# A change to a kernel

A Trainium2 kernel in raw Bass. Each change is traced through the code before it is run; then its result is given, and at the end why.

## The inputs

From the reference program:

~~~python
D_MODEL = 1024
BATCH = 1
SEQ = 256
DEPTH = 2
GRID_W = 64
CTX_LEN = 256
N_MIXERS = 2
MIXER_ATTN = 0
MIXER_POOL = 1
N_HEADS = 8
HEAD_DIM = 64
V_DIM = 2 * HEAD_DIM
QK_WIDTH = N_HEADS * 2 * HEAD_DIM
V_WIDTH = N_HEADS * V_DIM
ROPE_BASE = 10000.0
ROPE_PAIRS_PER_AXIS = HEAD_DIM // 4
POOL_WINDOWS = (2, 4, 8, 16)
N_POOL_GROUPS = len(POOL_WINDOWS)
POOL_GROUP = D_MODEL // N_POOL_GROUPS
D_FF = -(-8 * D_MODEL // (3 * 256)) * 256
Q_BLOCK = 128
ALPHA = (2.0 * DEPTH) ** 0.25
BETA = (8.0 * DEPTH) ** -0.25
LN_EPS = 1e-5
N_MOD = 6
N_ATTN_LAYERS = (DEPTH + 1) // 2
N_POOL_LAYERS = DEPTH // 2
DEPTH_2 = 1
PLE_DIM = 256
GLA_HEADS = 4
GLA_DK = D_MODEL // 8
GLA_DV = D_MODEL // 4
GLA_GATE_RANK = 16
GLA_GATE_TAU = 16.0
GLA_CHUNK = 64
MOBA_HEADS = 8
MOBA_DH = D_MODEL // 8
MOBA_BLOCK = 256
MOBA_TOPK = 3
MOBA_QCHUNK = 32
D_FF_2 = 4 * D_MODEL
EPS = 1e-6
N_IN = sum(IN_SPLITS)
_drawn_inputs = setup_inputs
def setup_inputs(seed=0):
    out = dict(first_inputs(seed))
    for name, value in second_inputs(seed + 1).items():
        if name != "x":
            out[name + "_2"] = value
    return out
def setup_inputs(seed=0):
    import zlib
    import numpy as np
    out = dict(_drawn_inputs(seed))
    spreads = {}
    factors = {'b_mod': 7.852,
     'attn_lambda': 8.0,
     'attn_subln_g': 8.0,
     'pool_scale': 8.0,
     'norm_mix_2': 3.105,
     'gla_gate_w2_2': 3.196,
     'gla_gate_b_2': 8.0,
     'gla_out_norm_2': 7.36,
     'moba_q_norm_2': 8.0,
     'moba_k_norm_2': 8.0,
     'norm_ple_2': 200.0,
     'norm_mlp_2': 8.0,
     'p_2': 6.368,
     'w_ple_gate_2': 8.0,
     'w_ple_2': 6.358}
    for name, (base, spread) in spreads.items():
        noise = np.random.default_rng([zlib.crc32(name.encode()), seed]).standard_normal(out[name].shape)
        drawn = base * np.exp(spread * noise) if base else spread * noise
        out[name] = __import__('jax').numpy.asarray(drawn.astype(out[name].dtype))
    for name, factor in factors.items():
        out[name] = (out[name] * factor).astype(out[name].dtype)
    return out
~~~

## The kernel

This version passes the check below. Parts that the changes do not touch are left out, as marked.

~~~python
# ... lines 1 to 3 stand in the diff
import concourse.bass as bass
from concourse import mybir
fp32 = mybir.dt.float32
f32r = mybir.dt.float32r
ALU = mybir.AluOpType
ACT = mybir.ActivationFunctionType
AXX = mybir.AxisListType.X
P = 128
D = 1024
KT = D // P
S = 256
TT = S // P
F1 = 2816
# ... lines 17 to 25 left out
CW = 512
LRP = 2 * GRANK
VEC_IN = 16 * (LRP // GRANK + 1)
RAW, WL, WS = 6, 12, 8
MQK = (0, 4, 1, 5, 2, 6, 3, 7)
MKEYS = (slice(0, P), slice(P, 3 * P))
SUBS = {}
# ... lines 33 to 36 left out
    SUBS[_name] = _n
    _n += _count
NSUB = _n
UNITS = {}
# ... lines 41 to 44 left out
    UNITS[_name] = _n
# ... lines 46 to 53 left out
NMOD0 = 4
VECS = [(0, 2), (0, 3), (0, 4), (0, 5), (1, 0), (1, 1), (1, 2), (1, 3), (1, 4), (1, 5)]
MT = 4
# ... lines 57 to 77 stand in the diff
    c = np.zeros((P, C_END), np.float32)
    p = np.arange(P)
    c[:, C_ID:C_ID + P] = np.eye(P)
# ... lines 81 to 83 left out
    row = np.repeat(np.arange(S // 64, dtype=np.float32), 64)
# ... lines 85 to 126 left out
def at_least(eng, sem, value):
    if isinstance(value, int) and value <= 0:
        return
    eng.wait_ge(sem, value)
def build(nc, a, cst_d, pool_d, out):
    ctx = ExitStack()
    with ctx:
        def sem(name):
            return ctx.enter_context(nc.semaphore(name))
        def sb(stack, name, shape, dt=fp32):
            return stack.enter_context(nc.sbuf_tensor(name, shape, dt))
# ... lines 138 to 145 left out
        cst = sb(ctx, "cst", [P, C_END + 8])
# ... lines 147 to 150 left out
        cols = sb(ctx, "cols", [P, 113])
# ... lines 152 to 154 left out
        ps = ctx.enter_context(nc.psum_tensor("ps", [P, 8, 512], fp32))
        ident = cst[:, C_ID:C_ID + P]
        sA = ExitStack()
        modraw = sb(sA, "modraw", [P, MT, D])
# ... lines 159 to 161 left out
        tf = sb(sTf, "tf", [P, 2, 512])
        sTf.close()
        offsets = sb(sA, "offsets", [P, D], f32r)
        tfrow = tf[:, :, :].rearrange("p a c -> p (a c)")
        ro = lnp[:, :, :].rearrange("p u (t c) -> p u t c", t=TT)
        xT = lnp[:, :, :].rearrange("p u (k s) -> p (u k) s", s=S)
        modrow = sb(sA, "modrow", [P, 512])
# ... lines 169 to 174 stand in the diff
        lamt = sb(sLam, "lamt", [P, 256])
        sLam.close()
        picks = sb(sA, "picks", [P, 256], f32r)
        lam2 = sb(sA, "lam2", [P, 8])
        subg = sb(sA, "subg", [P, 24])
        sG1 = ExitStack()
        g1b = sb(sG1, "g1b", [P, D])
        sG1.close()
        wPool1 = sb(sA, "wPool1", [P, D], f32r)
        g2b0 = sb(sA, "g2b0", [P, D])
        sAtt = ExitStack()
        v = sb(sAtt, "v", [P, 4, D])
        qT = sb(sAtt, "qT", [P, H, S])
        kT = sb(sAtt, "kT", [P, H, 512])
        sPrj = ExitStack()
# ... lines 190 to 196 stand in the diff
        am = sb(sCore, "am", [P, 2, 512])
# ... lines 198 to 201 left out
        sIni = ExitStack()
# ... lines 203 to 209 stand in the diff
        psb = sb(sPs, "psb", [P, D])
        sPs.close()
        wPool0 = sb(sL1, "wPool0", [P, D], f32r)
        sF = ExitStack()
        hH = sb(sF, "hH", [P, F1 // P, S], f32r)
        hL = sb(sF, "hL", [P, F1 // P, S], f32r)
# ... lines 216 to 280 left out
        acc_done, acc_out, mixed = sem("acc_done"), sem("acc_out"), sem("mixed")
        t_done, t_f, t_hi, t_lo = sem("t_done"), sem("t_f"), sem("t_hi"), sem("t_lo")
        x_in = [sem(f"x_in{i}") for i in range(NMOD0)]
        ctx_in, cols_in, cst_in, cst2_in = (sem(n) for n in ("ctx_in", "cols_in", "cst_in", "cst2_in"))
        tokens_in, c_hi, c_lo = sem("tokens_in"), sem("c_hi"), sem("c_lo")
        small_in, rot_done, zeros, xq_hi, xq_lo = (sem(n) for n in ("small_in", "rot_done", "zeros", "xq_hi", "xq_lo"))
# ... lines 287 to 296 stand in the diff
        o_sq, o_ss, o_sd, o_norm = sem("o_sq"), sem("o_ss"), sem("o_sd"), sem("o_norm")
        ln_in, ln_var, ln_sd, ln_x = sem("ln_in"), sem("ln_var"), sem("ln_sd"), sem("ln_x")
        ln_hat, lncol_ready, tile0_done, half_done = (sem(n) for n in ("ln_hat", "lncol_ready", "tile0_done", "half_done"))
        hat_half, x3_norm, x3_hi, x3_lo = (sem(n) for n in ("hat_half", "x3_norm", "x3_hi", "x3_lo"))
# ... lines 301 to 307 stand in the diff
        lrw_in, lr_hi, lr_lo, lr_done, lr_Tc = (sem(n) for n in ("lrw_in", "lr_hi", "lr_lo", "lr_done", "lr_Tc"))
# ... lines 309 to 326 left out
        def score_pair(r):
            b = 4 if r == 1 else 2 * ((r + 1) % 2)
            return ps[:, b:b + 2, :]
        def side(j):
            return ps[:, 6:8, :] if j == 0 else ps[:, 4:6, :]
        def pbank(j):
# ... lines 333 to 352 stand in the diff
        def _(sp):
            def piece(n, parts):
                slot = (n // 2) % RAW
                at_least(sp, w_used, n - WL + 2)
                for (lo, hi), src in parts:
                    shape = src.shape
                    dst = raw[:, slot, :].rearrange("p (k c) -> p k c", k=shape[1])[:, :, lo:hi]
                    sp.dma_start(dst, src).then_inc(w_raw[slot], 32 // len(parts))
# ... lines 361 to 365 left out
            def rows_of(n, w, k0, kn):
                for k in range(k0, k0 + kn, 2):
                    piece(n + k - k0, [((0, D), by_k(w)[:, k:k + 2, :])])
            for m in range(NMOD0):
                for h in range(2):
                    sp.dma_start(mod0[:, 2 * m + h, :], a["mod_first"][:, m, h, :]).then_inc(mod0_in[m], 16)
# ... lines 372 to 377 stand in the diff
                if c == 2:
                    sp.dma_start(cst[:, C_DIST:C_END], cst_d[:, C_DIST:C_END]).then_inc(cst2_in, 16)
                    sp.dma_start(x[:, :, :], a["x"].rearrange("b (t p) d -> p (b t) d", p=P)).then_inc(tokens_in, 16)
            rows_of(SUBS["wo"], a["attn_w_o"][0], 0, KT)
# ... lines 382 to 394 left out
            sp.wait_ge(w_used, SUBS["pool"] - WL + 2)
            sp.dma_start(raw[:, slot, :].rearrange("p (g c) -> p g c", g=8),
                         a["pool_w"][0].rearrange("g (k p) o -> p (g k) o", p=P)).then_inc(w_raw[slot], 32)
# ... lines 398 to 410 left out
            for i in range(4):
                t, lo = i // 2, i % 2 * CW
                sp.wait_ge(x_done, i + 1)
                sp.dma_start(out[0, t * P:(t + 1) * P, lo:lo + CW], x[:, t, lo:lo + CW]).then_inc(out_done, 16)
            sp.wait_ge(out_done, 16 * 4)
# ... lines 416 to 441 stand in the diff
                        vec_write(vec)
                    if n - 2 in WRITE_AT:
# ... lines 444 to 463 stand in the diff
                else:
                    pool.wait_ge(ln_x, TT * k)
                for j, w in enumerate((a["ln_g"], a["ln_b"])):
                    pool.dma_start(lnp[:, j, :], w[k // 2, k % 2:k % 2 + 1, :].to_broadcast([P, D])).then_inc(ln_in, 16)
            pool.wait_ge(mod_acc, NMOD0)
            pool.wait_ge(w_hi, 11)
# ... lines 470 to 482 stand in the diff
                    .then_inc(lrw_in, 16)
# ... lines 484 to 486 left out
            def link(ins):
                links[0] += 1
# ... lines 489 to 505 stand in the diff
            ln_load(2)
            pool.wait_ge(t_done, GROUPS["pool"] + 4)
            vec_load(IN_FF0)
            ln_load(3)
            vec_write(IN_FF0)
            pool.wait_ge(scr_in, 16 * written[0])
# ... lines 512 to 515 left out
            pool.dma_start(gbb[:, :], a["gla_gate_b_2"].to_broadcast([P, 512])).then_inc(vec_in, 16)
# ... lines 517 to 526 left out
        def _(act):
            links = [0]
            def link(ins):
                links[0] += 1
                ins.then_inc(act_self, 1)
                act.wait_ge(act_self, links[0])
# ... lines 533 to 590 left out
            nc.scalar.activation(cT[:, :, 0:2].rearrange("p k r -> p r k"),
                                 cols[:, 0:16].rearrange("p (r k) -> p r k", r=2), ACT.Silu).then_inc(cT_ready, 1)
            nc.scalar.activation(subg[:, 0:2], cols[:, 112:113].to_broadcast([P, 2]), ACT.Copy, scale=1.0 - LAM_INIT)\
                .then_inc(cT_ready, 1)
            def hi_x(c, shift, scale):
                act.wait_ge(x_in[c], 16)
                for k in range(2):
                    part_ = tf[:, c % 2, k * S:(k + 1) * S]
                    at_least(act, xq_lo, 2 * (c - 2) + k + 1)
                    link(nc.scalar.activation(part_, xT[:, 2 * c + k, :], ACT.Identity,
                                              bias=shift[:, k:k + 1], scale=scale[:, k:k + 1]))
                    nc.scalar.activation(aH[:, 2 * c + k, :], part_, ACT.Copy).then_inc(xq_hi, 1)
            def hi_ctx(j, shift, scale):
# ... lines 604 to 608 left out
                for k in range(2):
                    ins = nc.scalar.activation(tmp[:, k, :], ctxT[:, 2 * j + k, :], ACT.Identity,
                                               bias=shift[:, k:k + 1], scale=scale[:, k:k + 1])
# ... lines 612 to 614 left out
            for c in range(NMOD0):
# ... lines 616 to 618 left out
                adv(2 * c)
# ... lines 620 to 625 stand in the diff
            hi_ctx(0, *mc(0))
# ... lines 627 to 654 left out
            def exps(r):
# ... lines 656 to 658 left out
                for m in range(2):
                    ins = nc.scalar.activation(ex[:, r % 2, m, :], score_pair(r)[:, m, :], ACT.Exp,
                                               bias=stat[:, 8 * (r % 2) + m:8 * (r % 2) + m + 1],
# ... lines 662 to 778 left out
            def swiglu(layer):
                n, un, g = SUBS[f"in{layer}"], UNITS[f"in{layer}"], GROUPS[f"in{layer}"]
                def one(c):
# ... lines 782 to 795 left out
                    nc.scalar.activation(sil[:, c % 2, :, :], src, ACT.Silu).then_inc(silu_done, 1)
                    adv(n + 4 * c + WS + 3)
                def high(c):
# ... lines 799 to 802 left out
                    nc.scalar.activation(hH[:, 2 * c:2 * c + 2, :], hid[:, c % 2, :, :], ACT.Copy).then_inc(h_hi, 1)
# ... lines 804 to 808 left out
                for c in range(3, 11):
                    one(c)
                    high(c - 1)
                high(10)
                for k in range(F1 // P - WS):
# ... lines 814 to 819 stand in the diff
            swiglu(0)
            n = SUBS["pool"]
            for j in range(2):
                act.wait_ge(pool_w, j + 1)
# ... lines 824 to 839 left out
            def rms_tile(t, after, value):
                act.wait_ge(after, value)
                link(nc.scalar.activation(xn[:, t, :], x[:, t, :], ACT.Square, accum_out=stat[:, 56 + t:57 + t]))
                nc.scalar.activation(stat[:, 60 + t:61 + t], stat[:, 56 + t:57 + t], ACT.Sqrt, bias=eps[:, 1:2],
                                     scale=1.0 / D).then_inc(rms_sd, 1)
# ... lines 845 to 1031 left out
        def _(dve):
            links = [0]
            def link(ins):
                links[0] += 1
                ins.then_inc(dve_self, 1)
                dve.wait_ge(dve_self, links[0])
# ... lines 1038 to 1088 left out
            def mod_put(c):
                dve.wait_ge(mod_sel, c + 1)
                for w in range(2):
                    ins = V.scalar_tensor_tensor(
                        out=modcol[:, 0, w, 2 * c:2 * c + 2, :],
                        in0=ps[:, 7, 4 * w:4 * w + 4].rearrange("p (k r) -> p k r", r=2), scalar=float(w),
                        in1=bcol[:, 8 * w + 2 * c:8 * w + 2 * c + 2].unsqueeze(2).to_broadcast([P, 2, 2]),
                        op0=ALU.add, op1=ALU.add)
                ins.then_inc(mod_out, 1)
            steps = [0]
# ... lines 1099 to 1137 stand in the diff
            dve.wait_ge(cT_ready, 2)
            for c in range(NMOD0):
# ... lines 1140 to 1230 left out
            def put_o(q):
                link(V.reciprocal(einv[:, 4 * q:4 * q + 4], esum[:, 0, 4 * q:4 * q + 4]))
                dve.wait_ge(o_done, 4 * q + 4)
                V.tensor_tensor(ot[:, q // 2, (q % 2) * CW:(q % 2) * CW + CW].rearrange("p (h d) -> p h d", d=P),
                                ps[:, 6 + q % 2, :].rearrange("p (h d) -> p h d", d=P),
                                einv[:, 4 * q:4 * q + 4].unsqueeze(2).to_broadcast([P, 4, P]), ALU.mult).then_inc(o_out, 1)
            def square_sum(b):
                dve.wait_ge(o_sq, b + 1)
                V.tensor_reduce(stat[:, 16 + 4 * b:20 + 4 * b], tf[:, b % 2, :].rearrange("p (h d) -> p h d", d=P), AXX,
                                ALU.add).then_inc(o_ss, 1)
            def normed(t):
                o3 = ot[:, t, :].rearrange("p (h d) -> p h d", d=P)
                dve.wait_ge(o_sd, t + 1)
                link(V.reciprocal(stat[:, 16 + 8 * t:24 + 8 * t], stat[:, 32 + 8 * t:40 + 8 * t]))
                V.tensor_tensor(o3, o3, stat[:, 16 + 8 * t:24 + 8 * t].unsqueeze(2).to_broadcast([P, H, P]), ALU.mult)\
                    .then_inc(o_norm, 1)
            for r in range(16):
# ... lines 1248 to 1254 left out
                if r in (6, 10):
                    square_sum((r - 6) // 4)
                elif r == 15:
                    normed(0)
                    square_sum(2)
# ... lines 1260 to 1269 stand in the diff
            def lncol_of(k):
                gc = [gcol[:, 34 + 16 * k + 8 * j:42 + 16 * k + 8 * j] for j in range(2)]
                shift, scale = (modcol[:, k, which, :, 0:1].rearrange("p k r -> p (k r)") for which in (2, 3))
                V.tensor_tensor(lncol[:, k, 0, :], gc[0], scale, ALU.mult)
# ... lines 1274 to 1281 stand in the diff
            def finish(k):
                dve.wait_ge(ln_in, 32 * (k + 1))
                for t in range(TT):
                    link(V.tensor_tensor(x[:, t, :], x[:, t, :], lnp[:, 0, :], ALU.mult))
                    V.tensor_tensor(x[:, t, :], x[:, t, :], lnp[:, 1, :], ALU.add).then_inc(ln_x, 1)
            def ln(k, stage, gate_, name, n):
# ... lines 1288 to 1290 left out
                for t in range(TT):
                    if t == 1:
                        lo_t(name, 0, norm=norm)
                    if t == 0:
                        dve.wait_ge(vec_in_place[IN_FF0 if k else 0], 16)
# ... lines 1296 to 1329 left out
            def ln_pool():
# ... lines 1331 to 1385 left out
                def hidden(t, cols):
                    V.scalar_tensor_tensor(out=hm[:, t, cols], in0=hm[:, t, cols], scalar=stat[:, 54 + t:55 + t],
                                           in1=sh1b[:, cols], op0=ALU.mult, op1=ALU.add).then_inc(pool_h, 1)
# ... lines 1389 to 1396 left out
                def low_x3(t, j, q):
# ... lines 1398 to 1403 left out
                    cols = slice(t * P, (t + 1) * P)
                    V.tensor_tensor(aL[:, k0:k0 + 2, cols], tf[:, g % 2, 2 * q * P:2 * q * P + 2 * P].rearrange("p (k s) -> p k s", k=2),
                                    aH[:, k0:k0 + 2, cols].bitcast(fp32), ALU.subtract).then_inc(x3_lo if q == 0 else t_lo, 1)
# ... lines 1407 to 1412 stand in the diff
                centred(0, full)
# ... lines 1414 to 1421 left out
                link(centred(1, halves[1]))
# ... lines 1423 to 1429 stand in the diff
                dve.wait_ge(pool_h, 1)
                affine(0)
                scaled(0)
                dve.wait_ge(ln_x, TT + 1)
# ... lines 1434 to 1440 stand in the diff
                hat(0, halves[1], ln_hat)
# ... lines 1442 to 1446 left out
                dve.wait_ge(pool_h, TT + 1)
# ... lines 1448 to 1462 left out
            def swiglu(layer):
# ... lines 1464 to 1471 left out
                def beside(c, j):
                    if layer == 0:
                        if j == 0 and c in FF0_PUT:
                            vec_put(FF0_PUT[c])
                        if c >= 1 and (c, j) != (10, 2):
                            vec_steps(1)
                        if j == 2 and c in (3, 5, 7):
                            vec_steps(1)
                        elif (c, j) == (9, 2):
                            dve.wait_ge(ln_in, 64)
                            dve.wait_ge(vec_in_place[5], 16)
                            link(V.tensor_tensor(tfrow, lnp[:, 1, :], sc1b[:, :], ALU.mult))
# ... lines 1484 to 1521 left out
                dve.wait_ge(t_done, GROUPS[("x1", "x3")[layer]] + 4)
# ... lines 1523 to 1530 left out
                for k in range(F1 // P - WS):
# ... lines 1532 to 1534 left out
                    if layer == 0:
# ... lines 1536 to 1540 left out
                        if k == 0:
# ... lines 1542 to 1548 stand in the diff
                            vec_put(7)
                        if k < 12:
                            vec_steps(1)
                        elif k == 12:
                            dve.wait_ge(pscale_in, 16)
# ... lines 1554 to 1559 stand in the diff
                        adv(SUBS["pool"] + j)
            def gated(j):
# ... lines 1562 to 1566 left out
                V.tensor_tensor(w, w, gate_.to_broadcast([P, 2, 2, 256]), ALU.mult).then_inc(pool_w, 1)
# ... lines 1568 to 1574 left out
            def rms(k, name, stage, following):
                gain = gcol[:, 8 * k:8 * k + 8]
                n = SUBS[following]
                for t in range(TT):
# ... lines 1579 to 1584 left out
                    V.tensor_tensor(xt, pair(UNITS[stage] + t), xt, ALU.add).then_inc(acc_out, 1)
# ... lines 1586 to 1797 left out
            for i in range(4):
                t, b = i // 2, i % 2
                columns = slice(b * CW, (b + 1) * CW)
# ... lines 1801 to 1807 left out
                V.tensor_tensor(x[:, t, columns], x[:, t, columns], gt, ALU.add).then_inc(x_done, 1)
        @block.tensor
        def _(pe):
            T = nc.tensor
# ... lines 1812 to 1817 left out
            def chunk_mm(n, units, acts, t_need=None, after_sub=None):
                for s in range(4):
# ... lines 1820 to 1822 left out
                    for un, (xh, xl) in zip(units, acts):
                        if s == 0:
# ... lines 1825 to 1832 stand in the diff
                                ins = columns_T(n + s, un, xh, xl, k)
# ... lines 1834 to 1842 left out
            def columns_T(n, un, x_h, x_l, k):
                for b in range(4):
                    dst = pair(un)[:, b // 2, (b % 2) * S:(b % 2) * S + S]
# ... lines 1846 to 1950 left out
            def idle_mm(count, bank=7):
                for _ in range(count):
                    T.matmul(ps[:, bank, :], hH[:, 0, 0:P], hH[:, 2:4, :], start=True, stop=True)
# ... lines 1954 to 1986 left out
            def tile_ready(name, src, cond, value, t=1):
                def go():
                    pe.wait_ge(cond, value)
                    tile_groups(name, src, t)
                return go
# ... lines 1992 to 1998 left out
            def mod_select(c):
                pe.wait_ge(mod_row, c + 1)
                if c:
                    pe.wait_ge(mod_out, c)
                for k in range(4):
# ... lines 2004 to 2023 stand in the diff
            pe.wait_ge(zeros, 1)
# ... lines 2025 to 2080 left out
            for c in range(2, 6):
                def beside(sub, c=c):
                    if (c, sub) == (3, 1):
# ... lines 2084 to 2091 stand in the diff
                        heads(1)
                    elif c in (3, 4) and sub == 2:
                        heads(2 * c - 3)
                    elif (c, sub) == (5, 1):
                        scores(0)
                        scores(1)
                un = UNITS["k"] + 2 * (c - 2)
                chunk_mm(n + 4 * c, [un, un + 1], [C, X], c_lo if c == 2 else None, beside)
            def values(r):
# ... lines 2101 to 2104 left out
                elif r in (8, 12):
                    pe.wait_ge(o_out, r // 4 - 1)
                o = ps[:, 6 + (r // 4) % 2, (r % 4) * P:(r % 4) * P + P]
                for k in range(4):
# ... lines 2109 to 2117 stand in the diff
                if r >= 1:
                    values(r - 1)
                pe.wait_ge(mixed, r + 1)
# ... lines 2121 to 2139 stand in the diff
                    pe.wait_ge(acc_out, un + c + 1)
                    group(g + c, [hid[:, c, t, k * P:(k + 1) * P] for k in range(2) for t in range(TT)])
                first_mm(n, un, name, tile_ready(name, x, ln_hat, 2) if layer == 0 else lambda: x3_groups(1))
                hid_group(0)
                for c in range(2, 11):
                    if layer == 0:
                        chunk_mm_T(n + 4 * c, un + c, aH, aL)
                    else:
# ... lines 2148 to 2169 stand in the diff
                        at_least(pe, t_lo, GROUPS["pool"])
                    elif j == 2:
                        idle_mm(2, 3)
                        pe.wait_ge(pool_h, TT + 1)
# ... lines 2174 to 2177 left out
                    if t == 1:
# ... lines 2179 to 2190 stand in the diff
                pe.wait_ge(acc_out, un + t - 1)
                for b in range(2):
                    T.matmul(pair(un + t)[:, b, :], pick, ab[:, b * CW:(b + 1) * CW], start=True, stop=False,
# ... lines 2194 to 2212 left out
            def x3_groups(t):
                for j in range(2):
                    if j == 0:
                        pe.wait_ge(hat_half, t + 1)
                    else:
                        pe.wait_ge(ln_hat, TT + t + 1)
# ... lines 2219 to 2381 left out
            rows_mm(SUBS["bra"], UNITS["bra"], oaH, oaL, KT, None,
                    hooks={(3, 0): lambda: moba(0), (4, 0): lambda: moba(1), (5, 0): lambda: moba(2),
# ... lines 2384 to 2386 left out
            rows_mm(SUBS["brb"], UNITS["brb"], aH, aL, KT, GROUPS["ob"],
                    hooks={(2, 0): ob_last, (4, 1): tile_ready("y", xn, oa_ready, 2, 0)})
            rows_mm(SUBS["wo2"], UNITS["wo2"], aH, aL, KT, GROUPS["y"],
                    hooks={(3, 0): tile_ready("y", xn, oa_ready, 3), (6, 1): tile_ready("rms1", xn, xn_ready, TT + 1, 0)})
# ... lines 2391 to 2401 left out
            rows_mm(SUBS["down"], UNITS["down"], uH, uL, F2 // P, hidden="up", lead=2,
                    hooks={(30, 1): tile_ready("rms2", xn, xn_ready, 2 * TT + 1, 0)})
# ... lines 2404 to 2406 left out
            rows_mm(SUBS["pg"], UNITS["pg"], aH, aL, KT, GROUPS["rms2"],
# ... lines 2408 to 2414 stand in the diff
    def columns(v):
        return np.asarray(v).reshape(-1, P).T
# ... lines 2417 to 2423 stand in the diff
                                            "moba_q_norm_2")]
        + [columns(v[k]) for k in (0, 2, 3) for v in (g, b)], axis=1)
    first = np.asarray(inputs["w_mod"])[0, :, 0:2 * D].reshape(2, 4, P, 2, NMOD0, 256)
# ... lines 2427 to 2446 left out
~~~

## The check

Each version is built for the chip and then run in the instruction-level simulator with its race detector on. The run must end, and the outputs must be finite and agree with the reference within bounds. A version can fail by a data race, a semaphore race, a deadlock, NaN or inf, wrong values, a read of memory that it has not written, or a refusal by the build. The simulator fills memory that was never written with NaN and refuses most reads of bytes that still belong to an earlier tile.

## Change 1, to the kernel above

~~~diff
--- before.py
+++ after.py
@@ -1,3 +1,4 @@
+import itertools
 import math
 from contextlib import ExitStack
 import numpy as np
@@ -57,21 +58,12 @@
 WHICH = {3: 2, 4: 3}
 IN_QKV, IN_FF0, IN_FF1 = 3, 9, 10
 QKV_STEPS = {(c, j): ((2, 2, 1, 2), (2, 1, 1, 1), (2, 2, 2, 1), (1, 2, 2, 0))[c - 2][j] for c in range(2, 6) for j in range(4)}
-QKV_SELECT = {(3, 2): 0}
 QKV_PUT = {(3, 2): 0}
 QKV_BANK = (0, 2, 6, 0, 2, 6, 0, 2, 6, 0)
 QKV_FREE = (0, 0, 0, 1, 2, 3, 4, 5, 6, 7)
-TOTAL_BANK = {8: 0}
-TOTAL_AFTER = {2: 1}
-LATE_TOTALS = {14: 1, 16: 2}
-QUARTERED = (0, 1, 2, 3, 4, 5, 6, 7, 9)
-QUARTER_SLOT = {0: 1, 1: 1, 2: 2, 3: 0, 4: 1, 5: 0, 6: 1, 7: 0, 9: 0}
-QUARTER_BANK = {0: 0, 2: 2}
-WRITE_AT = {14: (0,), 28: (1, 2), 41: (3,), 48: (4,), 55: (5,), 66: (6,)}
-BIAS_BEHIND = {0: 1, 3: 5, 4: 6, 5: 7, 7: 9}
-FF0_SELECT = {3: 3, 5: 4, 7: 5, 10: 6}
+ROWS = tuple(v for v in range(len(VECS)) if VECS[v][1] not in WHICH)
+WRITE_AT = {14: (0,), 41: (3,), 48: (4,), 55: (5,), 66: (6,)}
 FF0_PUT = {4: 3, 6: 4, 8: 5}
-ROW_PSB = range(3, 8)
 C_ID, C_SELC, C_ONE, C_COS, C_SIN, C_DIST, C_TRI, C_TRS, C_IND, C_END = np.cumsum(
     [0, 128, 2, 128, 64, 64, 384, 128, 128, 2]).tolist()
 def shape_constants():
@@ -169,6 +161,8 @@
         esum = modrow[:, 0:32].rearrange("p (m r) -> p m r", m=2)
         einv = modrow[:, 32:48]
         modcol = sb(sA, "modcol", [P, 2, 4, KT, 2])
+        vcol = sb(sA, "vcol", [P, len(VECS) * KT])
+        cb = sb(sA, "cb", [P, D])
         bcol = cols[:, 16:112]
         cT = sb(sA, "cT", [P, KT, 32])
         sLam = ExitStack()
@@ -190,7 +184,6 @@
         cH = sb(sPrj, "cH", [P, KT, S], f32r)
         cL = sb(sPrj, "cL", [P, KT, S], f32r)
         rt = sb(sPrj, "rt", [P, 2, TT, 512])
-        vrow = sb(sPrj, "vrow", [P, D])
         sPrj.close()
         sCore = ExitStack()
         ot = sb(sCore, "ot", [P, TT, D])
@@ -203,7 +196,7 @@
         mod0 = sb(sIni, "mod0", [P, 2 * NMOD0, 2048])
         sIni.close()
         sL1 = ExitStack()
-        g2b1 = sb(sL1, "g2b1", [P, D])
+        g2b1 = g2b0
         sh1b = sb(sL1, "sh1b", [P, D])
         sc1b = sb(sL1, "sc1b", [P, D])
         sPs = ExitStack()
@@ -287,10 +280,9 @@
         mod0_in = [sem(f"mod0_in{i}") for i in range(NMOD0)]
         mod_in = [sem(f"mod_in{i}") for i in range(MT)]
         mod_acc, mod_row, mod_sel, mod_out = (sem(n) for n in ("mod_acc", "mod_row", "mod_sel", "mod_out"))
-        vec_step, vec_sum = sem("vec_step"), sem("vec_sum")
+        vec_step, cb_in, cb_ready = sem("vec_step"), sem("cb_in"), sem("cb_ready")
         scr_in, pscale_in = sem("scr_in"), sem("pscale_in")
-        bias_in = {v: sem(f"bias_in{v}") for v in QUARTERED}
-        vec_in_place = {v: sem(f"vec_in_place{v}") for v in QUARTERED}
+        vec_in_place = {v: sem(f"vec_in_place{v}") for v in ROWS}
         cT_zero, cT_ready = sem("cT_zero"), sem("cT_ready")
         lam_sum, lam_exp = sem("lam_sum"), sem("lam_exp")
         s_max, s_exp, o_done, o_out = (sem(n) for n in ("s_max", "s_exp", "o_done", "o_out"))
@@ -301,7 +293,7 @@
         ab_hi, ab_lo, ones_r, x2_mid, x3_mean = (sem(n) for n in ("ab_hi", "ab_lo", "ones_r", "x2_mid", "x3_mean"))
         silu_done, half_unit, low_part, gated_done = (sem(n) for n in ("silu_done", "half_unit", "low_part", "gated_done"))
         h_hi, h_lo = sem("h_hi"), sem("h_lo")
-        pool_in, pool_h, pool_w = sem("pool_in"), sem("pool_h"), sem("pool_w")
+        pool_in, pool_h, pool_w, sh1_ready = sem("pool_in"), sem("pool_h"), sem("pool_w"), sem("sh1_ready")
         act_self, dve_self, pool_self = sem("act_self"), sem("dve_self"), sem("pool_self")
         rms_sd, xn_ready = sem("rms_sd"), sem("xn_ready")
         gains_in, gcol_ready = sem("gains_in"), sem("gcol_ready")
@@ -333,20 +325,8 @@
             return ps[:, 4 + j, :]
         def tbank(g):
             return ps[:, 4 + g % 2, :]
-        def vec_acc(v):
-            return (g2b0 if v < IN_QKV else g2b1 if v < IN_FF0 else psb)[:, :]
-        def quarters(v):
-            if QUARTER_SLOT[v] == 2:
-                return lamt[:, :]
-            return modrow[:, 256 * QUARTER_SLOT[v]:256 * QUARTER_SLOT[v] + 256]
-        def vec_row(v):
-            if v in ROW_PSB:
-                return psb[:, :]
-            if v == 1:
-                return vrow[:, :]
-            if v < IN_FF0 - 1:
-                return modraw[:, (KT * v + KT - 1) % MT, :]
-            return vec_acc(v)
+        def vec_of(v):
+            return vcol[:, KT * v:KT * v + KT]
         scratch = nc.dram_tensor("vec_scratch", (len(VECS), D), fp32, kind="Internal").ap()
         block = ctx.enter_context(nc.Block())
         @block.sync
@@ -372,6 +352,8 @@
                 sp.dma_start(xT[:, 2 * m:2 * m + 2, :], a["x_cols"][:, 2 * m:2 * m + 2, :]).then_inc(x_in[m], 16)
                 for c in range(2):
                     sp.dma_start(raw[:, m, c * D:(c + 1) * D], a["qkv_first"][:, m, c, :]).then_inc(w_raw[m], 16)
+                if m == 1:
+                    sp.dma_start(cb[:, :], a["c"].to_broadcast([P, D])).then_inc(cb_in, 16)
             sp.dma_start(ctxT, a["ctx_cols"]).then_inc(ctx_in, 16)
             for c in range(2, 6):
                 chunk(SUBS["qkv"] + 4 * c, a["attn_w_qkv"][0], c * CW)
@@ -416,26 +398,15 @@
         @block.gpsimd
         def _(pool):
             nc.gpsimd.memset(cT[:, :, :], 0.0).then_inc(cT_zero, 1)
-            def bias_load(v):
-                layer, m = VECS[v]
-                pool.dma_start(quarters(v)[0:P:32, :], a["b_mod"][layer, m * D:(m + 1) * D].rearrange("(j c) -> j c", j=4))\
-                    .then_inc(bias_in[v], 16)
             written = [0]
             def vec_write(v):
                 pool.wait_ge(mod_out, NMOD0 + v + 1)
-                pool.dma_start(scratch[v, :].rearrange("(j c) -> j c", j=4), quarters(v)[0:P:32, :]).then_inc(scr_in, 16)
+                pool.dma_start(scratch[v, :].rearrange("(p k) -> p k", k=KT), vec_of(v)).then_inc(scr_in, 16)
                 written[0] += 1
             def vec_bring(v):
-                layer, m = VECS[v]
-                if m in (3, 4):
-                    with nc.allow_non_contiguous_dma(reason="one vector by columns"):
-                        pool.dma_start(modcol[:, layer, WHICH[m], :, 0:1].rearrange("p k r -> p (k r)"),
-                                       scratch[v, :].rearrange("(k p) -> p k", p=P)).then_inc(vec_in_place[v], 16)
-                else:
-                    dst = {0: g1b, 3: g2b0, 4: sh1b, 5: sc1b, 6: g1b, 9: g2b1}[v]
-                    pool.dma_start(dst[:, :], scratch[v:v + 1, :].to_broadcast([P, D])).then_inc(vec_in_place[v], 16)
+                dst = {0: g1b, 3: g2b0, 4: sh1b, 5: sc1b, 6: g1b, 9: g2b1}[v]
+                pool.dma_start(dst[:, :], scratch[v:v + 1, :].to_broadcast([P, D])).then_inc(vec_in_place[v], 16)
             def vec_load(v):
-                layer, m = VECS[v]
                 for k in range(KT):
                     n = KT * v + k
                     for vec in WRITE_AT.get(n, ()):
@@ -444,20 +415,13 @@
                         pool.wait_ge(scr_in, 16 * written[0])
                         for vec in WRITE_AT[n - 2]:
                             vec_bring(vec)
-                            if vec in BIAS_BEHIND:
-                                bias_load(BIAS_BEHIND[vec])
                     if n >= MT:
-                        if k == MT - 1 and v <= IN_FF0 - 1 and v - 1 not in ROW_PSB and v != 2:
-                            pool.wait_ge(vec_sum, v)
-                        else:
-                            pool.wait_ge(vec_step, n - MT + 1)
+                        pool.wait_ge(vec_step, n - MT + 1)
                     elif n == 2:
                         pool.wait_ge(c_hi, 4)
                     if n == KT * (IN_FF0 - 1) + 4:
-                        pool.wait_ge(vec_sum, ROW_PSB[-1] + 1)
                         pool.dma_start(psb[:, :], a["pool_scale"].to_broadcast([P, D])).then_inc(pscale_in, 16)
-                    pool.dma_start(modraw[:, n % MT, :], a["w_mod"][layer][k * P:(k + 1) * P, m * D:(m + 1) * D])\
-                        .then_inc(mod_in[n % MT], 16)
+                    pool.dma_start(modraw[:, n % MT, :], a["mod_rows"][v, k, :, :]).then_inc(mod_in[n % MT], 16)
             def ln_load(k):
                 if k == 0:
                     pool.wait_ge(t_done, GROUPS["k"] + 4)
@@ -470,13 +434,8 @@
             vec_load(0)
             pool.dma_start(lamt[:, :], a["attn_lambda"].rearrange("a l d -> a (l d)").to_broadcast([P, 256]))\
                 .then_inc(small_in, 16)
-            pool.wait_ge(mod_out, NMOD0)
-            bias_load(0)
             for v in range(1, IN_QKV):
                 vec_load(v)
-            pool.wait_ge(vec_step, KT * IN_QKV)
-            pool.wait_ge(lam_sum, 1)
-            bias_load(2)
             pool.dma_start(gcol[:, :], a["gains"]).then_inc(gains_in, 16)
             with nc.allow_non_contiguous_dma(reason="16 columns of w_in"):
                 pool.dma_start(lrw[:, :, :], a["w_in_2"][0].rearrange("(k p) n -> p k n", p=P)[:, :, LR0:LR0 + GRANK])\
@@ -489,17 +448,10 @@
                 ins.then_inc(pool_self, 1)
                 pool.wait_ge(pool_self, links[0])
             vec_load(IN_QKV)
-            pool.wait_ge(acc_out, UNITS["wo"] + 2)
-            bias_load(3)
-            bias_load(4)
             vec_load(IN_QKV + 1)
             ln_load(1)
             for v in range(IN_QKV + 2, IN_FF0):
                 vec_load(v)
-            vec_write(7)
-            pool.wait_ge(scr_in, 16 * written[0])
-            vec_bring(7)
-            bias_load(BIAS_BEHIND[7])
             pool.wait_ge(vec_step, KT * IN_FF0)
             pool.dma_start(poolm[:, :, :, :].rearrange("p t g s -> p t (g s)"), pool_d.rearrange("p (t x) -> p t x", t=TT))\
                 .then_inc(pool_in, 16)
@@ -620,6 +572,9 @@
                 act.wait_ge(mod_out, c + 1)
                 hi_x(c, *mc(c))
                 adv(2 * c + 1)
+                if c == 2:
+                    act.wait_ge(cb_in, 16)
+                    nc.scalar.activation(cb[:, :], cb[:, :], ACT.Silu).then_inc(cb_ready, 1)
             mc = modulated(0, 0, 1)
             adv(8)
             act.wait_ge(ctx_in, 16)
@@ -814,6 +769,7 @@
                     adv(SUBS[f"out{layer}"] + WS + k)
                     if layer == 0 and k == 8:
                         act.wait_ge(ln_in, 64)
+                        act.wait_ge(sh1_ready, 1)
                         nc.scalar.activation(pick, cst[0:64, C_SELC:C_SELC + 1].to_broadcast([64, P]), ACT.Copy).then_inc(ones_r, 1)
                         nc.scalar.activation(ab, lnp[0:64, 1, :], ACT.Copy, scale=ALPHA).then_inc(ab_hi, 1)
             ln(0, SUBS["in0"], "x1")
@@ -1099,39 +1055,21 @@
             def vec_steps(count):
                 for _ in range(count):
                     n = steps[0]
-                    k = n % KT
+                    if n == 0:
+                        dve.wait_ge(cb_ready, 1)
                     dve.wait_ge(mod_in[n % MT], 16 * (n // MT + 1))
                     tile = modraw[:, n % MT, :]
-                    before = vec_acc(n // KT)
-                    total = vec_row(n // KT) if k == KT - 1 else before
-                    if k == 0:
-                        if n // KT == IN_FF0:
-                            dve.wait_ge(vec_sum, IN_FF0)
-                        at_least(dve, vec_step, n)
-                        ins = V.tensor_scalar(total, tile, cT[:, 0, 0:1], None, ALU.mult)
-                    else:
-                        dve.wait_ge(vec_step, n)
-                        if k == KT - 1 and n // KT - 1 in ROW_PSB and n // KT in ROW_PSB:
-                            dve.wait_ge(vec_sum, n // KT)
-                        ins = V.scalar_tensor_tensor(out=total, in0=tile, scalar=cT[:, k, 0:1],
-                                                     in1=before, op0=ALU.mult, op1=ALU.add)
-                    ins.then_inc(vec_step, 1)
+                    V.scalar_tensor_tensor(out=tile, in0=tile, scalar=1.0, in1=cb[:, :], op0=ALU.mult, op1=ALU.mult,
+                                           accum_out=vcol[:, n:n + 1]).then_inc(vec_step, 1)
                     steps[0] += 1
             def vec_put(v):
                 layer, m = VECS[v]
                 one = 1.0 if m in (1, 4) else 0.0
-                dve.wait_ge(vec_sum, v + 1)
-                if v not in QUARTERED:
-                    b0 = 48 * layer + 8 * m
-                    V.scalar_tensor_tensor(
-                        out=modcol[:, layer, WHICH[m], :, :],
-                        in0=ps[:, TOTAL_BANK[v], 0:16].rearrange("p (k r) -> p k r", r=2),
-                        scalar=one, in1=bcol[:, b0:b0 + 8].unsqueeze(2).to_broadcast([P, KT, 2]),
-                        op0=ALU.add, op1=ALU.add).then_inc(mod_out, 1)
-                else:
-                    dve.wait_ge(bias_in[v], 16)
-                    V.scalar_tensor_tensor(out=quarters(v), in0=ps[:, QUARTER_BANK.get(v, 6), 0:256], scalar=one,
-                                           in1=quarters(v), op0=ALU.add, op1=ALU.add).then_inc(mod_out, 1)
+                dve.wait_ge(vec_step, KT * (v + 1))
+                b0 = 48 * layer + 8 * m
+                dst = vec_of(v) if v in ROWS else modcol[:, layer, WHICH[m], :, 0:1].rearrange("p k r -> p (k r)")
+                V.scalar_tensor_tensor(out=dst, in0=vec_of(v), scalar=one, in1=bcol[:, b0:b0 + 8],
+                                       op0=ALU.add, op1=ALU.add).then_inc(mod_out, 1)
             V.memset(g1b[:, 0:CW + P], 0.0).then_inc(zeros, 1)
             for j, value in enumerate((LN_EPS, RMS_EPS)):
                 V.memset(eps[:, j:j + 1], value)
@@ -1260,10 +1198,10 @@
             lo_t("o", 0, gain=subg)
             put_o(3)
             lo_t("o", 1, gain=subg)
+            square_sum(3)
+            normed(1)
             vec_put(1)
             vec_put(2)
-            square_sum(3)
-            normed(1)
             vec_steps(3)
             for j in range(2, 4):
                 lo_t("o", j, gain=subg)
@@ -1274,8 +1212,7 @@
                 link(V.tensor_tensor(lncol[:, k, 1, :], gc[1], scale, ALU.mult))
                 return V.tensor_tensor(lncol[:, k, 1, :], lncol[:, k, 1, :], shift, ALU.add)
             dve.wait_ge(gcol_ready, 1)
-            dve.wait_ge(vec_in_place[1], 16)
-            dve.wait_ge(vec_in_place[2], 16)
+            dve.wait_ge(mod_out, NMOD0 + 3)
             for j in range(2):
                 V.tensor_tensor(lncol[:, 2, j, :], gcol[:, 66 + 8 * j:74 + 8 * j], gcol[:, 0:8], ALU.mult)
             lncol_of(0).then_inc(lncol_ready, 1)
@@ -1407,6 +1344,7 @@
                 full, halves = slice(0, D), (slice(0, CW), slice(CW, D))
                 dve.wait_ge(ln_x, TT)
                 dve.wait_ge(vec_in_place[3], 16)
+                dve.wait_ge(sh1_ready, 1)
                 residual(0)
                 spread(0)
                 dve.wait_ge(ln_var, TT + 1)
@@ -1423,7 +1361,6 @@
                 hidden(1, halves[1])
                 for j in range(2):
                     low(j)
-                vec_put(IN_FF0 - 1)
                 adv(first + 2)
                 for j in range(2, 4):
                     low(j)
@@ -1434,7 +1371,6 @@
                 pooled(0)
                 spread(0)
                 dve.wait_ge(mod_out, NMOD0 + IN_FF0)
-                dve.wait_ge(vec_in_place[7], 16)
                 lncol_of(1).then_inc(lncol_ready, 1)
                 rstd(2, 0)
                 hat(0, halves[0], hat_half)
@@ -1542,7 +1478,7 @@
                             link(V.tensor_tensor(sc1b[:, :], sc1b[:, :], lnp[:, 0, :], ALU.mult))
                         elif k == 1:
                             dve.wait_ge(vec_in_place[4], 16)
-                            link(V.tensor_tensor(sh1b[:, :], sh1b[:, :], tfrow, ALU.add))
+                            V.tensor_tensor(sh1b[:, :], sh1b[:, :], tfrow, ALU.add).then_inc(sh1_ready, 1)
                         elif k == 2:
                             vec_put(6)
                         elif k == 8:
@@ -1554,6 +1490,7 @@
                             dve.wait_ge(vec_in_place[6], 16)
                             link(V.tensor_tensor(g1b[:, :], g1b[:, :], psb[:, :], ALU.mult))
                             gated(0)
+                            vec_put(8)
                 if layer == 0:
                     gated(1)
                     for j in range(2):
@@ -1825,8 +1762,6 @@
                             at_least(pe, acc_out, QKV_FREE[un] if un < UNITS["wo"] else un - 1)
                             if un == UNITS["k"]:
                                 pe.wait_ge(mod_out, NMOD0)
-                            elif un == UNITS["v"]:
-                                pe.wait_ge(mod_out, NMOD0 + 1)
                         for kk in range(2):
                             k = 2 * s + kk
                             if un in (UNITS["k"], UNITS["k"] + 2):
@@ -2004,20 +1939,6 @@
                     ins = T.matmul(ps[:, 7, 2 * k:2 * k + 2], modrow[:, k * P:(k + 1) * P],
                                    cst[:, C_SELC:C_SELC + 2], start=True, stop=True)
                 ins.then_inc(mod_sel, 1)
-            def vec_total(v):
-                layer, m = VECS[v]
-                pe.wait_ge(vec_step, KT * (v + 1))
-                pe.wait_ge(mod_out, NMOD0 + TOTAL_AFTER.get(v, v))
-                row = vec_row(v)
-                if v in QUARTERED:
-                    for j in range(4):
-                        ins = T.matmul(ps[32 * j:32 * j + 32, QUARTER_BANK.get(v, 6), 0:256], cst[:, C_ONE:C_ONE + 32],
-                                       row[:, 256 * j:256 * j + 256], start=True, stop=True)
-                else:
-                    for k in range(KT):
-                        ins = T.matmul(ps[:, TOTAL_BANK[v], 2 * k:2 * k + 2], row[:, k * P:(k + 1) * P], cst[:, C_ONE:C_ONE + 2],
-                                       start=True, stop=True)
-                ins.then_inc(vec_sum, 1)
             def zero_mm(count, bank):
                 for _ in range(count):
                     T.matmul(ps[:, bank, :], g1b[:, CW:CW + P], g1b[:, 0:CW], start=True, stop=True)
@@ -2084,8 +2005,6 @@
                         pe.wait_ge(acc_out, 4)
                     elif (c, sub) == (4, 3):
                         pe.wait_ge(t_lo, GROUPS["k"] + 4)
-                    if (c, sub) in QKV_SELECT:
-                        vec_total(QKV_SELECT[c, sub])
                     if (c, sub) == (2, 1):
                         heads(0)
                     elif (c, sub) == (2, 2):
@@ -2109,9 +2028,6 @@
                     ins = T.matmul(o, at[:, r % 2, k, :],
                                    v[:, k, h * P:(h + 1) * P], start=k == 0, stop=k == 3)
                 ins.then_inc(o_done, 1)
-            def late_totals(r):
-                if r in LATE_TOTALS:
-                    vec_total(LATE_TOTALS[r])
             for r in range(16):
                 if r < 14:
                     scores(r + 2)
@@ -2121,19 +2037,15 @@
                 if r == 0:
                     pe.wait_ge(s_exp, 2)
                 group(GROUPS["att"] + r, [am[:, r % 2, k * P:(k + 1) * P] for k in range(4)])
-                if r == 13:
-                    pe.wait_ge(o_out, 3)
-                late_totals(r)
             values(15)
             pe.wait_ge(o_norm, 1)
             group(GROUPS["o"], [ot[:, 0, k * P:(k + 1) * P] for k in range(4)])
             group(GROUPS["o"] + 1, [ot[:, 0, (4 + k) * P:(5 + k) * P] for k in range(4)])
-            late_totals(16)
             def o_last():
                 pe.wait_ge(o_norm, 2)
                 tile_groups("o", ot, 1)
             rows_mm(SUBS["wo"], UNITS["wo"], aH, aL, KT, GROUPS["o"],
-                    hooks={(5, 0): o_last, (0, 1): lambda: pe.wait_ge(mod_out, NMOD0 + IN_QKV), (6, 1): tile_ready("x1", x, ln_hat, 1, 0)})
+                    hooks={(5, 0): o_last, (6, 1): tile_ready("x1", x, ln_hat, 1, 0)})
             def swiglu(layer, name):
                 n, un, g = SUBS[f"in{layer}"], UNITS[f"in{layer}"], GROUPS[f"in{layer}"]
                 def hid_group(c):
@@ -2148,22 +2060,14 @@
                         chunk_mm_halves(n + 4 * c, "in1", c)
                     if c == 2:
                         hid_group(1)
-                    if layer == 0 and c in FF0_SELECT:
-                        vec_total(FF0_SELECT[c])
-                    elif layer == 1 and c == 10:
-                        vec_total(IN_FF0)
-                def beside(k):
-                    if layer == 0 and k == 6:
-                        vec_total(7)
                 hooks = {} if layer == 0 else {(20, 1): tile_ready("rms0", x, ln_hat, 2 * TT + 1, 0)}
-                rows_mm(SUBS[f"out{layer}"], UNITS[f"out{layer}"], hH, hL, F1 // P, None, beside,
+                rows_mm(SUBS[f"out{layer}"], UNITS[f"out{layer}"], hH, hL, F1 // P,
                         hidden=f"in{layer}", hooks=hooks, window=6 if layer == 0 else WS, halves=(0, 1) if layer == 0 else (), lead=0 if layer == 0 else 2)
             swiglu(0, "x1")
-            pe.wait_ge(mod_out, NMOD0 + IN_FF0 - 1)
             pe.wait_ge(pool_in, 16)
             for t, (lo, hi) in enumerate(((0, P + 8), (P - 8, S))):
                 if t == 1:
-                    idle_mm(3, 3)
+                    idle_mm(10, 3)
                 pe.wait_ge(pool_h, t + 1)
                 for j in range(4):
                     if t == 0:
@@ -2179,12 +2083,9 @@
                         ins.then_inc(t_done, 1)
                 if t == 0:
                     pe.wait_ge(acc_out, UNITS["out0"] + 2)
-                    vec_total(IN_FF0 - 1)
             n, un = SUBS["pool"], UNITS["pool"]
             for t in range(TT):
-                if t == 1:
-                    pe.wait_ge(mod_out, NMOD0 + IN_FF0)
-                else:
+                if t == 0:
                     pe.wait_ge(ones_r, 1)
                     pe.wait_ge(ab_hi, 1)
                     pe.wait_ge(ab_lo, 1)
@@ -2408,7 +2309,7 @@
                     hooks={(5, 0): tile_ready("rms2", xn, xn_ready, 3 * TT), (1, 1): p_group})
             pe.wait_ge(t_lo, GROUPS["p"] + 1)
             rows_mm(SUBS["ple"], UNITS["ple"], pH, pL, 2, GROUPS["p"], halves=(0, 1))
-_INS = ["x", "w_mod", "b_mod", "ln_g", "ln_b", "attn_w_qkv", "attn_lambda", "attn_w_o", "pool_w", "pool_scale",
+_INS = ["x", "c", "ln_g", "ln_b", "attn_w_qkv", "attn_lambda", "attn_w_o", "pool_w", "pool_scale",
         "ffn_w_in", "ffn_w_out", "p_2", "w_in_2", "gla_gate_w2_2", "gla_gate_b_2", "w_branch_a_2", "w_branch_b_2",
         "w_out_2", "w_up_2", "w_down_2", "w_ple_gate_2", "w_ple_2"]
 def laid_out(inputs):
@@ -2417,7 +2318,15 @@
     laid = {name: np.ascontiguousarray(inputs[name]) for name in _INS}
     laid["x_cols"] = np.asarray(inputs["x"])[0].T.reshape(KT, P, S).transpose(1, 0, 2)
     laid["ctx_cols"] = np.asarray(inputs["ctx"])[0].T.reshape(KT, P, S).transpose(1, 0, 2)
-    laid["cols"] = np.concatenate([columns(inputs[name]) for name in ("c", "c_ctx", "b_mod", "attn_subln_g")], axis=1)
+    by_rows = [VECS[v] for v in ROWS]
+    bias = np.asarray(inputs["b_mod"]).reshape(2, 6, D)
+    laid["cols"] = np.concatenate(
+        [columns(inputs[name]) for name in ("c", "c_ctx")]
+        + [bias[e].reshape(P, KT) if e in by_rows else columns(bias[e]) for e in itertools.product(range(2), range(6))]
+        + [columns(inputs["attn_subln_g"])], axis=1)
+    w = np.asarray(inputs["w_mod"]).reshape(2, D, 6, D)
+    laid["mod_rows"] = np.stack([w[layer, :, m].T.reshape(P, KT, D).transpose(1, 0, 2) if (layer, m) in by_rows
+                                 else w[layer, :, m].T.reshape(KT, P, D) for layer, m in VECS])
     g, b = (np.asarray(inputs[name]).reshape(4, D) for name in ("ln_g", "ln_b"))
     laid["gains"] = np.concatenate(
         [columns(inputs[name]) for name in ("norm_mix_2", "norm_mlp_2", "norm_ple_2", "gla_out_norm_2", "moba_k_norm_2",
~~~

### Trace

1. Hunks in order.
- Imports and constants: `itertools` is added. The bank, slot and quarter tables go, `ROWS` is new, and `WRITE_AT` loses 28 (vectors 1, 2).
- Buffers: `vcol` [P, 80] and `cb` [P, D] join `sA`. `vrow` leaves `sPrj`, and `g2b1` becomes `g2b0`.
- Semaphores: `vec_sum`, `bias_in` and three `vec_in_place` go. `cb_in`, `cb_ready` and `sh1_ready` come.
- Sync: `cb` is loaded from `a["c"]` at m == 1.
- Gpsimd: bias loads go, `vec_write` reads `vcol`, `vec_bring` serves rows only, `mod_rows` feeds `modraw`, and several waits leave.
- Scalar: Silu on `cb` at c == 2, and a wait on `sh1_ready` before `pick`/`ab`.
- Vector: `vec_steps` becomes a product with `accum_out`. `vec_put` works on `vcol`. Puts 1, 2 and 8 move.
- Tensor: `vec_total` and its waits leave, and `idle_mm(3, 3)` becomes `idle_mm(10, 3)`.
- Host: `cols` gets bias by rows or by columns, and `mod_rows` is new.

2. Host layout. `WHICH` has keys 3 and 4, so `ROWS` = (0, 3, 4, 5, 6, 9), and vectors 1, 2, 7, 8 go by columns. For a row vector, `.T.reshape(P, KT, D).transpose(1, 0, 2)` puts output p*8+k at [k, p], so `vcol[p, 8v+k]` is output 8p+k. The bias is `bias[e].reshape(P, KT)`, the same index, and the scratch write uses `"(p k) -> p k"`. For a column vector, `.reshape(KT, P, D)` gives output 128k+p, which matches `columns(bias[e])` and modcol's k. Modulations (0, 0) and (0, 1), read by `mod_put`, are not in `VECS` and stay by columns. The width is 8+8+96+1 = 113, as declared. Indices agree.

3. The step instruction. `out=tile, in0=tile, scalar=1.0, in1=cb`, both multiplied, with `accum_out=vcol[:, n:n+1]`. All operands are fp32 SBUF. The Trainium skill states that two tensor sources rule out the two-port modes, so the exact in-place overlap is read before it is written at each element. The sum over 1024 inputs is the intended dot product if the accumulator adds. The skill tells of fused reduce but not of this op's reduce operator, so a little risk stays here.

4. Is `cb` ready at n = 0? The load increments `cb_in` by 16. Scalar does `act.wait_ge(cb_in, 16)`, Silu, then `cb_ready`, and vector waits `cb_ready` 1 when n == 0. Later steps follow in program order. The scalar instruction sits at c == 2 of the first loop, behind `mod_out` 3. Printed vector steps begin with `QKV_STEPS` at c = 2, after the four `mod_put`, so no cycle appears.

5. `modraw` reuse. n = 0..3 fill slots 0..3. n = 4 waits `vec_step` 1, n = 40 waits 37, n = 71 waits 68. Vector waits `mod_in[n % 4]` at 16*(n//4+1): n = 40 gives 176, the eleventh load of slot 0. The product written into the slot is done when its increment is seen, and no total row lives in `modraw` any longer. Closed.

6. Put counts. `vec_put(v)` waits `vec_step` 8(v+1) on its own engine, so too few earlier steps would hang. QKV gives 7+5+7+5 = 24. Put 0 at (3, 2) has at least 10 and needs 8. Puts 1 and 2 need 24 and have it. In the feed-forward, with three j per c, put 3 at c = 4 has 24+3+10 = 37 against 32, put 4 at c = 6 has 44 against 40, and put 5 at c = 8 has 51 against 48. Put 6 at k == 2 has at least 61 against 56, put 7 at k == 8 at least 67 against 64.

7. Put 8 moved to k == 12 and needs 72. The printed calls give 24+3+32+12 = 71. Does it hang one short? Lines 1248 to 1254, 1288 to 1329 and 1464 to 1540 are left out and can hold further `vec_steps`. The old kernel needed 72 before `poolm` was loaded, which the pool matmuls wait for through `pool_in`. So at least one call is unseen; one placed in `ln_pool` instead would hang. This is not shown, and remains a risk.

8. Gpsimd against vector. At n = 14 gpsimd waits `mod_out` 5 with loads 0..13 issued, and put 0 needs only 8. At n = 41 it waits put 3, reached with 37 visible steps. At n = 66 it waits put 6, reached near 61. No cycle. `mod_out` rises in vector order 0..9, so `NMOD0 + v + 1` names the right put even with 1, 2, 7 and 8 not written to scratch. `written` counts only issued writes, and each bring waits 16 times that before reading DRAM.

9. Is `vcol` read by the scratch DMA while later steps write? Those write other columns. RAW inside the put is covered by `dve.wait_ge(vec_step, KT * (v + 1))`. Only r = 0 of `modcol` is written for these entries, and the printed reader `lncol_of` takes `0:1`. `dve.wait_ge(mod_out, NMOD0 + 3)` and `NMOD0 + IN_FF0` precede its two calls.

10. `g2b1 = g2b0`. Vector 3 lands at n = 43 for the `ln_pool` residual. Vector 9 is loaded after `t_done` reaches pool + 4 and written after `mod_out` 14, whose put follows in vector order if it stands after `ln_pool`. Its steps need loads gated on pool matmuls that depend on `ln_pool`'s own `pool_h`. So the overwrite comes after both residual reads. The old accumulator uses of `g2b0` are gone. Closed.

11. PSUM waits removed. The `o_out` 3 wait at r == 13 protected bank 6 from total 1 at r == 14. The (0, 1) hook's `mod_out` wait matches total 2 in bank 2. Wait `NMOD0 + 1` before the v unit matches total 0 in bank 0. Each departs with the matmul it guarded. In the pool stage, total 8 in bank 0 leaves with its wait too. `idle_mm(10, 3)` follows `acc_out` at out0 + 2, so bank 3 has been evacuated; only the count changes. `rows_mm` without the two positional arguments is also how the `down` call is made.

12. `g1b` holds the zeros for `zero_mm`; vector 0 now overwrites it without a PE total in the chain. Put 0 stands at (3, 2), after vector has waited `mod_sel` four times and works on QKV results. The exact `zero_mm` calls are left out, but an early warm-up lies before that point in PE order.

13. Other removed waits. `pool_scale` enters `psb` at n = 68 after `vec_step` 65; no steps accumulate there now. `gcol`/`lrw` loads can issue after `vec_step` 20 rather than 24; their declarations are left out. `sh1_ready` comes from the k == 1 add; scalar waits it before `ab`, and `ln_pool` waits it before `residual(0)`. That add waits vector 4, brought at n = 50, so no cycle.

14. Space: `sA` grows 320+4096 bytes, `sPrj` and `sL1` each give back 4096. The total cannot be formed. Semaphores fall in number.

15. No certain fault was met. The riskiest new access is the `g2b0` overwrite by vector 9, closed by `pool.wait_ge(mod_out, NMOD0 + v + 1)`. The residual doubts are the unseen step before put 8, the accumulator operator, and the earlier `gcol`/`lrw` loads. The forecast is a pass.

Verdict before the run: it passes the check (chance of passing: 77 in 100).

### Result

The version passed the check. It also gave the right result on a Trainium2 chip.

## Why change 1 passed

A near version failed with a data race:

~~~text
RaceCondition: Single-core race (core 0)
WRITE(offsets) without proper synchronization with prior op READ(tf) which is DVE instruction #350, but this WRITE is only synchronized with DVE instructions through #346.
Prior Instruction I-2998 : DVE TensorTensor wait:S[vec_in_place4]>=16 out=[dt.float32@sh1b_set:[[1024, 128], [1, 1024]]] in=[dt.float32@sh1b_set:[[1024, 128], [1, 1024]], dt.float32@tf_set:[[1024, 128], [1, 1024]]] op=AluOpType.add  update:S[dve_self]++1
Current Instruction I-1208 : ACT Activation out=[dt.float32r@offsets_set:[[1024, 64], [1, 1024]]] in=[dt.float32@lnp_set+1024:[[2048, 64], [1, 1024]], 0, 1.4142135623730951, 0] func=ActivationFunctionType.Copy  update:S[ab_hi]++1
~~~

From that version to this one:

~~~diff
--- before.py
+++ after.py
@@ -294,5 +294,5 @@
         silu_done, half_unit, low_part, gated_done = (sem(n) for n in ("silu_done", "half_unit", "low_part", "gated_done"))
         h_hi, h_lo = sem("h_hi"), sem("h_lo")
-        pool_in, pool_h, pool_w = sem("pool_in"), sem("pool_h"), sem("pool_w")
+        pool_in, pool_h, pool_w, sh1_ready = sem("pool_in"), sem("pool_h"), sem("pool_w"), sem("sh1_ready")
         act_self, dve_self, pool_self = sem("act_self"), sem("dve_self"), sem("pool_self")
         rms_sd, xn_ready = sem("rms_sd"), sem("xn_ready")
@@ -770,4 +770,5 @@
                     if layer == 0 and k == 8:
                         act.wait_ge(ln_in, 64)
+                        act.wait_ge(sh1_ready, 1)
                         nc.scalar.activation(pick, cst[0:64, C_SELC:C_SELC + 1].to_broadcast([64, P]), ACT.Copy).then_inc(ones_r, 1)
                         nc.scalar.activation(ab, lnp[0:64, 1, :], ACT.Copy, scale=ALPHA).then_inc(ab_hi, 1)
@@ -1344,4 +1345,5 @@
                 dve.wait_ge(ln_x, TT)
                 dve.wait_ge(vec_in_place[3], 16)
+                dve.wait_ge(sh1_ready, 1)
                 residual(0)
                 spread(0)
@@ -1477,5 +1479,5 @@
                         elif k == 1:
                             dve.wait_ge(vec_in_place[4], 16)
-                            link(V.tensor_tensor(sh1b[:, :], sh1b[:, :], tfrow, ALU.add))
+                            V.tensor_tensor(sh1b[:, :], sh1b[:, :], tfrow, ALU.add).then_inc(sh1_ready, 1)
                         elif k == 2:
                             vec_put(6)
~~~

`tf` and `offsets` are overlaid: the code runs `sTf.close()` and then allocates `offsets` in `sA`. Vector adds `tfrow`, a view of `tf`, into `sh1b` at k == 1. Scalar's `ab` copy at k == 8 writes 64 partitions of `offsets`; the message prints that output.

The near version kept `link(...)` on the add. That makes vector wait for itself only, so scalar was ordered through DVE #346 while the reader was #350 (I-2998 against I-1208). The passing version makes the add increment `sh1_ready`, and scalar does `act.wait_ge(sh1_ready, 1)` before the copy.

The kernel before the change had no such wait. Its likely protection was indirect: `vec_total(7)` at tensor k == 6 waited `mod_out` at `NMOD0 + 7`, which `vec_put(6)` raises at k == 2, after the add; scalar's `adv` at k == 8 would then follow tensor progress. `adv` is left out. The change removed that matmul and its wait.

The deciding rule, that an overwrite by another engine needs a semaphore path from the earlier read, comes from the message; the overview page states the same for unsynchronised engines.

The trace in hindsight. The forecast was right. The trace reached the line but not its reason: step 13 says scalar waits `sh1_ready` "before `ab`" without noting that `offsets` overlays `tf`, and step 15 named `g2b0` as riskiest instead. Step 11 listed removed tensor waits and left out `vec_total(7)`, the likely old protection.

The counts recompute: 24 QKV steps, 59 visible before the output stage, 71 visible at put 8 against 72 needed. The pass settles that one more step runs before put 8, that the accumulator gives the needed sum, and that the `gcol` and `lrw` loads are ordered. Steps 7, 10, 12 and 13 leaned on left-out lines.

To carry over. When a change removes a matmul together with its wait, list every overlaid buffer whose reader and later writer on other engines that wait ordered indirectly, and check that a semaphore from the reader still reaches the writer.
